# A change to a kernel

A Trainium2 kernel in Tile. Each change is traced through the code before it is run; then its result is given, and at the end why.

## The inputs

From the reference program:

~~~python
D_MODEL = 2048
BATCH = 1
SEQ = 512
DEPTH = 1
CHUNK = 64
N_META = 16
HEAD_DIM = 128
SB_HEADS = 8
FOX_HEADS = 8
SB_WIDTH = SB_HEADS * HEAD_DIM
FOX_WIDTH = FOX_HEADS * HEAD_DIM
MIX_WIDTH = SB_WIDTH + FOX_WIDTH
C_IN = 3 * SB_WIDTH + 4 * FOX_WIDTH + FOX_HEADS
Q_BLOCK = 128
PEER_HEADS = 8
PEER_TOPK = 16
N_KEYS = 128
N_EXPERTS = N_KEYS * N_KEYS
D_KEY = 256
PEER_BLOCK = 128
EPS = 1e-6
kernel_name = "hymba_sbfox_peer_block"
_drawn_inputs = setup_inputs
def setup_inputs(seed: int = 0) -> dict:
    key = jax.random.key(seed)
    ks = jax.random.split(key, 15)
    f32 = jnp.float32
    nrm = lambda k, shape, s: jax.random.normal(k, shape, f32) * s
    gain = lambda k, shape: 1.0 + 0.02 * jax.random.normal(k, shape, f32)
    return {
        "x": nrm(ks[0], (BATCH, SEQ, D_MODEL), 1.0),
        "meta_tokens": nrm(ks[1], (N_META, D_MODEL), 1.0),
        "norm_mix": gain(ks[2], (DEPTH, D_MODEL)),
        "w_in": nrm(ks[3], (DEPTH, D_MODEL, C_IN), D_MODEL ** -0.5),
        "b_forget": jax.random.uniform(ks[4], (DEPTH, FOX_HEADS), f32, 1.0, 4.0),
        "fox_q_gain": gain(ks[5], (DEPTH, HEAD_DIM)),
        "fox_k_gain": gain(ks[6], (DEPTH, HEAD_DIM)),
        "sb_out_gain": gain(ks[7], (DEPTH, SB_WIDTH)),
        "fox_out_gain": gain(ks[8], (DEPTH, FOX_WIDTH)),
        "w_out": nrm(ks[9], (DEPTH, MIX_WIDTH, D_MODEL), MIX_WIDTH ** -0.5),
        "norm_ffn": gain(ks[10], (DEPTH, D_MODEL)),
        "peer_w_query": nrm(ks[11], (DEPTH, D_MODEL, PEER_HEADS * D_KEY), D_MODEL ** -0.5),
        "peer_sub_keys": nrm(ks[12], (DEPTH, PEER_HEADS, 2, N_KEYS, D_KEY // 2), (D_KEY // 2) ** -0.5),
        "peer_u": nrm(ks[13], (DEPTH, N_EXPERTS, D_MODEL), D_MODEL ** -0.5),
        "peer_v": nrm(ks[14], (DEPTH, N_EXPERTS, D_MODEL), PEER_HEADS ** -0.5),
    }
def setup_inputs(seed=0):
    import zlib
    import numpy as np
    out = dict(_drawn_inputs(seed))
    spreads = {}
    factors = {'fox_q_gain': 4.804,
     'fox_k_gain': 4.974,
     'sb_out_gain': 8.268,
     'fox_out_gain': 15.421,
     'norm_ffn': 8.418}
    for name, (base, spread) in spreads.items():
        noise = np.random.default_rng([zlib.crc32(name.encode()), seed]).standard_normal(out[name].shape)
        drawn = base * np.exp(spread * noise) if base else spread * noise
        out[name] = __import__('jax').numpy.asarray(drawn.astype(out[name].dtype))
    for name, factor in factors.items():
        out[name] = (out[name] * factor).astype(out[name].dtype)
    return out
~~~

## The kernel

This version passes the check below. Parts that the changes do not touch are left out, as marked.

~~~python
import math
from contextlib import ExitStack
import concourse.bass as bass
import concourse.tile as tile
from concourse import mybir
from concourse.masks import make_identity
from concourse._compat import with_exitstack
F32 = mybir.dt.float32
F32R = mybir.dt.float32r
F16 = mybir.dt.float16
BF16 = mybir.dt.bfloat16
I32 = mybir.dt.int32
U32 = mybir.dt.uint32
AF = mybir.ActivationFunctionType
OP = mybir.AluOpType
AX = mybir.AxisListType
PSUM = bass.MemoryType.PSUM
DRAM = bass.MemoryType.DRAM
P = 128
T = 512
NM = 16
S = T + NM
D = 2048
KD = D // P
NH = 8
NTB = T // P
TOPK = 16
PH = 8
TD0 = 128
TD = T - TD0
NDB = TD // P
EPS = 1e-6
NEG = -1e30
H = D // 2
GB = 32
NGB = TD // GB
GSC = 2.0 ** 15
NPRE = 32
GWAIT = 16
JC = 4
LEAD = 4
class Lanes:
    def __init__(self):
        self.q = {}
    def add(self, lane, gen, wait, m=False):
        self.q.setdefault(lane, []).append([gen, wait, m])
    def busy(self, lane):
        return bool(self.q.get(lane))
    def _step(self, lane):
        t = self.q[lane][0]
        try:
            t[1], t[2] = next(t[0])
        except StopIteration:
            self.q[lane].pop(0)
            return True
        return False
# ... lines 57 to 69 left out
    def catch_up(self, lane, n):
        while len(self.q.get(lane, ())) > n:
            self._step(lane)
    def drain(self):
        while any(self.q.values()):
            for lane in list(self.q):
                if self.q[lane]:
                    self._step(lane)
@with_exitstack
def hymba_peer(ctx: ExitStack, tc: tile.TileContext, xT, w_in, w_fl, b_fg, g_mix, g_q, g_k, g_merge,
               w_out, g_ffn, w_q, keysT, uT, u, v, out, dbg=None):
    nc = tc.nc
    dbg = dbg or {}
    def pool(name, bufs=1, **kw):
        return tc.tile_pool(name=name, bufs=bufs, **kw)
# ... lines 85 to 90 left out
    g_scr = scr.tile([NGB, P, P, GB], F32, name="g_scr")
    a_scr = scr.tile([NPRE, P, TD], F32, name="a_scr")
    h_scr = scr.tile([T, D], F32, name="h_scr")
    nc.scalar.preload_act_table_set("natural_log_exp_and_others")
    ident = cst.tile([P, P], F32, name="ident")
    make_identity(nc, ident)
    identb = cst.tile([P, P], BF16, name="identb")
# ... lines 98 to 102 left out
    ones = cst.tile([P, P], F32, name="ones")
    nc.vector.memset(ones, 1.0)
    eps = cst.tile([P, 1], F32, name="eps")
    nc.vector.memset(eps, EPS)
    tmpc = tmpp.tile([P, P], F32, name="tmpc")
    nones = fc.tile([P, P], F32R, name="nones")
    nc.vector.memset(tmpc, -1.0)
    nc.vector.tensor_copy(nones, tmpc)
    ntri = fc.tile([P, P], F32R, name="ntri")
    tmpd = tmpp.tile([P, P], F32, name="tmpd")
    nc.gpsimd.affine_select(tmpd, tmpc, pattern=[[-1, P]], compare_op=OP.is_ge, fill=0.0,
                            base=0, channel_multiplier=1)
    nc.vector.tensor_copy(ntri, tmpd)
    msb = fc.tile([P, 2 * P], BF16, name="msb")
    nc.gpsimd.memset(msb, 0.0)
    nc.gpsimd.affine_select(msb, msb, pattern=[[1, 2 * P]], compare_op=OP.is_gt, fill=NEG,
                            base=-P, channel_multiplier=-1)
    mfx = fc.tile([P, P], BF16, name="mfx")
    nc.gpsimd.memset(mfx, 0.0)
    nc.gpsimd.affine_select(mfx, mfx, pattern=[[-1, P]], compare_op=OP.is_ge, fill=NEG,
                            base=0, channel_multiplier=1)
    sel = fc.tile([NH, NH], F32R, name="sel")
    self32 = tmpp.tile([NH, NH], F32, name="self32")
    nc.vector.memset(self32, -1.0)
    nc.gpsimd.affine_select(self32, self32, pattern=[[-1, NH]], compare_op=OP.is_equal, fill=0.0,
                            base=0, channel_multiplier=1)
    nc.vector.tensor_copy(sel, self32)
    iota16 = cst.tile([P, TOPK], F32, name="iota16")
    nc.gpsimd.iota(iota16, pattern=[[1, TOPK]], base=0, channel_multiplier=0,
                   allow_small_or_imprecise_dtypes=True)
    iotar = tmpp.tile([P, P], F32, name="iotar")
    nc.gpsimd.iota(iotar, pattern=[[1, P]], base=0, channel_multiplier=0,
                   allow_small_or_imprecise_dtypes=True)
    iotah = cst.tile([P, P], F16, name="iotah")
    nc.vector.tensor_copy(iotah, iotar)
    tmp.close()
    gmix = cst.tile([P, KD], F32, name="gmix")
    gffn = cst.tile([P, KD], F32, name="gffn")
    gmer = cst.tile([P, KD], F32, name="gmer")
    gq = cst.tile([P, 1], F32, name="gq")
    gqs = cst.tile([P, 1], F32, name="gqs")
    scale = 1.0 / math.sqrt(P)
    gk = cst.tile([P, 1], F32, name="gk")
    bfg = cst.tile([NH, 1], F32, name="bfg")
    def rsqrt(pl, ss, n, shape, tag):
        def tl(n):
            if callable(pl):
                return pl(shape, F32, n + tag)
            return pl.tile(shape, F32, name=n + tag, tag=n, bufs=1)
# ... lines 152 to 158 left out
        nc.vector.scalar_tensor_tensor(t, va, -0.5, t, op0=OP.mult, op1=OP.mult)
        nc.vector.scalar_tensor_tensor(y, t, 1.5, y, op0=OP.add, op1=OP.mult)
        return y
    def split(hi, lo, src, lo_eng=None):
        nc.scalar.copy(hi, src)
        (lo_eng or nc.vector).tensor_tensor(lo, src, hi.bitcast(F32), op=OP.subtract)
    lanes = Lanes()
    ordered = {mybir.EngineType.PE, mybir.EngineType.Pool}
    stx = ExitStack()
# ... lines 168 to 171 left out
    def pj(name):
        return psF.tile([P, 512], F32, name=name, tag="pj", bufs=4)
    def pmisc(name):
        return psF.tile([P, 512], F32, name=name, tag="m", bufs=1)
    def project(wsrc, hh, hl, ranges, nm, lo_eng=None, ps=None, hfs=(0, 1)):
        ps = ps or [pj(f"pj_{nm}_{i}") for i in range(len(ranges))]
        for hf in hfs:
            wr = wp.tile([P, KD // 2, P], F32, name=f"wr_{nm}_{hf}", tag="wr", bufs=2)
            nc.sync.dma_start(wr, wsrc[:, hf * 8:hf * 8 + 8, :])
            for qd in range(2):
                wh = wp.tile([P, 4, P], F32R, name=f"wh_{nm}_{hf}{qd}", tag="wh", bufs=4)
                wl = wp.tile([P, 4, P], F32R, name=f"wl_{nm}_{hf}{qd}", tag="wl", bufs=4)
                split(wh, wl, wr[:, qd * 4:qd * 4 + 4, :], lo_eng)
                for kk in range(4):
                    k = hf * 8 + qd * 4 + kk
                    for n, (wt, ht) in enumerate(((wh, hh), (wh, hl), (wl, hh))):
                        for i, (lo, hi) in enumerate(ranges):
                            nc.tensor.matmul(ps[i][:, :hi - lo], wt[:, kk, :], ht[k][:, lo:hi],
                                             start=(k == 0 and n == 0), stop=(k == KD - 1 and n == 2))
                lanes.piece()
        return ps
    with ExitStack() as fctx:
        rawx = ExitStack()
        raw = rawx.enter_context(pool("raw", 16))
        KV = [(0, 264), (264, 528)]
        QR = [(NM, S)]
        raws = [None] * 16
        with ExitStack() as actx:
            at = actx.enter_context(pool("at", 2))
            qk = actx.enter_context(pool("qk", 1))
            def t2(shape, dtype, name):
                return at.tile(shape, dtype, name=name, tag="t2", bufs=15)
            hh, hl = [], []
            flr = raw.tile([P, KD, NH], F32, name="flr", tag="raw")
            flh = raw.tile([P, KD, NH], F32R, name="flh", tag="raw")
            fll = raw.tile([P, KD, NH], F32R, name="fll", tag="raw")
            ssq = raw.tile([P, S], F32, name="ssq", tag="raw")
            rstd = raw.tile([P, S], F32, name="rstd", tag="rstd", bufs=1)
            fps = [psZ.tile([P, 512], F32, name=f"pfl{i}", tag="z") for i in range(2)]
            q0 = pj("pq0")
            wq0 = {}
            for k in range(KD):
                if k % 8 == 0:
                    wr = wp.tile([P, KD // 2, P], F32, name=f"wr_q0_{k}", tag="wr", bufs=2)
                x = raw.tile([P, S], F32, name=f"xr{k}", tag="raw")
# ... lines 217 to 219 left out
                if k % 8 == 0:
                    for y in range(k, k + 8, 4):
                        nc.sync.dma_start(wr[:, y - k:y - k + 4, :], w_in[0][:, y:y + 4, :])
                        if y == 0:
                            nc.sync.dma_start(flr, w_fl)
                if k % 4 == 0:
                    wh = wp.tile([P, 4, P], F32R, name=f"wh_q0_{k}", tag="wh", bufs=4)
                    wl = wp.tile([P, 4, P], F32R, name=f"wl_q0_{k}", tag="wl", bufs=4)
# ... lines 228 to 232 left out
                if k == 0:
                    nc.gpsimd.tensor_copy(ssq, sq)
                else:
                    nc.gpsimd.tensor_tensor(ssq, ssq, sq, op=OP.add)
                xg = t2([P, S], F32, f"xg{k}")
                nc.vector.tensor_scalar(xg, x, gmix[:, k:k + 1], None, op0=OP.mult)
                a = big.tile([P, S], F32R, name=f"hh{k}", tag="hh")
                b = big.tile([P, S], F32R, name=f"hl{k}", tag="hl")
                split(a, b, xg)
                hh.append(a)
                hl.append(b)
                for n, (wt, ft, ht) in enumerate(((wh, flh, a), (wh, flh, b), (wl, fll, a))):
                    se = dict(start=(k == 0 and n == 0), stop=(k == KD - 1 and n == 2))
# ... lines 246 to 248 left out
            for t, src in ((gq, g_q), (gk, g_k), (bfg, b_fg), (gmer, g_merge), (gffn, g_ffn)):
                nc.sync.dma_start(t, src)
            nc.vector.tensor_scalar(gqs, gq, scale, None, op0=OP.mult)
            for i, (lo, hi) in enumerate(KV):
                pm = pj(f"pss{i}")
# ... lines 254 to 258 left out
            fb_ = raw.tile([NH, S], F32, name="fb", tag="raw")
# ... lines 260 to 262 left out
            fa_ = raw.tile([NH, S], F32, name="fa", tag="raw")
# ... lines 264 to 268 left out
            fc_ = raw.tile([NH, S], F32, name="fc", tag="raw")
            nc.vector.tensor_tensor_scan(fc_, fb_, fa_, 0.0, op0=OP.mult, op1=OP.add)
            fch = qk.tile([NH, S], F32R, name="fch")
            fcl = qk.tile([NH, S], F32R, name="fcl")
            split(fch, fcl, fc_)
            ssg = [raw.tile([P, T], F32, name=f"ssg{i}", tag="ssm", bufs=2) for i in range(2)]
            def qk_tiles(h):
                r = {}
                for nm, w in (("q", T), ("k", S)):
                    r[nm + "h"] = at.tile([P, w], F32R, name=f"{nm}h{h}", tag=nm + "h")
                    r[nm + "l"] = at.tile([P, w], F32R, name=f"{nm}l{h}", tag=nm + "l")
                return r
            def v_natural(c, ps, vh, vl):
                vt = t2([P, S], F32, f"vt{c}")
                for i, (lo, hi) in enumerate(KV):
                    nc.vector.tensor_tensor(vt[:, lo:hi], ps[i][:, :264], rstd[:, lo:hi], op=OP.mult)
                def g():
                    pm = pmisc(f"pv{c}").rearrange("p (b d) -> p b d", d=P)
                    for b in range(4):
                        nc.tensor.transpose(pm[:, b, :], vt[:, NM + b * P:NM + b * P + P], ident)
                    split(vh[:, :4, :], vl[:, :4, :], pm)
                    yield 1, True
                    pm = pmisc(f"pvm{c}")
                    nc.tensor.transpose(pm[:NM, :P], vt[:, :NM], ident)
                    split(vh[:NM, 4, :], vl[:NM, 4, :], pm[:NM, :P])
                return g()
            def v_tiles(c):
                lanes.catch_up("att", 1)
                return (at.tile([P, 5, P], F32R, name=f"vh{c}", tag="vh"),
                        at.tile([P, 5, P], F32R, name=f"vl{c}", tag="vl"))
            def finish_head(c, po):
                r = raw.tile([P, T], F32, name=f"o{c}", tag="raw")
                raws[c] = r
                nc.scalar.copy(r, po)
                sg = ssg[c // 8]
                if c % 8 == 0:
                    nc.gpsimd.tensor_tensor(sg, r, r, op=OP.mult)
                else:
                    sq = t2([P, T], F32, f"osq{c}")
                    nc.gpsimd.tensor_tensor(sq, r, r, op=OP.mult)
                    nc.gpsimd.tensor_tensor(sg, sg, sq, op=OP.add)
            def pass3(ah, al, bh, bl):
                return ((ah, bh), (ah, bl), (al, bh))
            units = [(P, 512, [(2, 0, 256), (3, 256, 256)]), (P, 384, [(1, 0, 128)]),
                     (P, 512, [(0, 0, 0)]), (NM, 512, [(4, 0, 0)])]
            def sb_att(c, q, vh, vl):
                zs, sps, wts = {}, {}, {}
                po = []
                def zmm(ui):
                    rows, w, blks = units[ui]
                    z = zs[ui] = psZ.tile([P, 512], F32, name=f"z{c}_{ui}", tag="z")
                    for bi, (b, off, t0) in enumerate(blks):
                        ks = slice(NM + b * P, NM + b * P + P) if b < 4 else slice(0, NM)
                        n = T - t0
                        for pi, (kk, qq) in enumerate(pass3(q["kh"], q["kl"], q["qh"], q["ql"])):
# ... lines 324 to 326 left out
                        if b < 4:
                            mw = 256 if b == 3 else 128
                            nc.tensor.matmul(z[:, off:off + mw], identb, msb[:, 256 - mw:],
                                             start=False, stop=True, skip_group_check=True)
# ... lines 331 to 334 left out
                    nc.vector.scalar_tensor_tensor(a[:rows, :w], z[:rows, :w], 0.0, a[:rows, :w],
                                                   op0=OP.max, op1=OP.add)
                    sh = t2([P, 512], F32R, f"sh{c}_{ui}")
                    sl = t2([P, 512], F32R, f"sl{c}_{ui}")
# ... lines 339 to 363 left out
                def av(ui):
                    rows, w, blks = units[ui]
                    if ui == 0:
                        po.append(psF.tile([P, 512], F32, name=f"po{c}", tag="o", bufs=1))
                    wh, wl = wts[ui]
                    for bi, (b, off, t0) in enumerate(blks):
                        n = T - t0
                        for pi, (vv, ww) in enumerate(pass3(vh[:rows, b, :], vl[:rows, b, :], wh, wl)):
                            f = ui == 0 and bi == 0 and pi == 0
                            nc.tensor.matmul(po[0][:, t0:], vv, ww[:rows, off:off + n],
                                             start=f, stop=True, skip_group_check=not f)
# ... lines 375 to 393 left out
            def sb_head(h):
                c = h
                q = qk_tiles(c)
                ps = project(w_in[h], hh, hl, QR, f"sq{h}") if h else [q0]
                x = t2([P, T], F32, f"xq{c}")
                nc.vector.scalar_tensor_tensor(x, ps[0], scale, rstd[:, NM:], op0=OP.mult, op1=OP.mult)
                split(q["qh"], q["ql"], x)
                ps = project(w_in[8 + h], hh, hl, KV, f"sk{h}")
                x = t2([P, S], F32, f"xk{c}")
                for i, (lo, hi) in enumerate(KV):
                    nc.vector.tensor_tensor(x[:, lo:hi], ps[i][:, :264], rstd[:, lo:hi], op=OP.mult)
                split(q["kh"], q["kl"], x)
                ps = project(w_in[16 + h], hh, hl, KV, f"sv{h}")
                vh, vl = v_tiles(c)
                lanes.add("misc", v_natural(c, ps, vh, vl), 1, True)
                lanes.add("att", sb_att(c, q, vh, vl), 1)
            def fox_norm(h, nm, ps, rng, gn, q):
                off = rng[0][0]
# ... lines 412 to 419 left out
                def g():
                    for i, (lo, hi) in enumerate(rng):
                        w = hi - lo
                        x, sq = xs[i]
                        pm = pmisc(f"pn{nm}{h}{i}")
                        nc.tensor.matmul(pm[:, :w], ones, sq[:, :w], start=True, stop=True)
                        y = rsqrt(t2, pm[:, :w], P, [P, w], f"{nm}{h}{i}")
                        nc.vector.scalar_tensor_tensor(x[:, :w], x[:, :w], gn, y, op0=OP.mult, op1=OP.mult)
                        split(q[nm + "h"][:, lo - off:hi - off], q[nm + "l"][:, lo - off:hi - off], x[:, :w])
                        if i + 1 < len(rng):
                            yield 1, True
                return g()
            def fox_att(h, q, vh, vl):
                c = 8 + h
                pts = [[at.tile([P, T - b * P], F32R, name=f"p{x}{c}{b}", tag=f"p{x}{b}", bufs=1)
                        for b in range(4)] for x in "hl"]
                pmt = [t2([NM, T], F32R, f"pm{x}{c}") for x in "hl"]
                pns = {}
                def zmm(tb):
                    wd = NM + P * (tb + 1)
                    rngs = [(0, wd)] if wd <= 512 else [(0, 272), (272, wd)]
                    zs = []
                    for ri, (lo, hi) in enumerate(rngs):
                        z = psZ.tile([P, 512], F32, name=f"fz{c}{tb}{ri}", tag="z")
# ... lines 444 to 453 left out
                    mx = at.tile([P, 4], F32, name=f"mx{c}{tb}", tag="mx", bufs=4)
                    for ri, (lo, hi) in enumerate(rngs):
                        nc.vector.reduce_max(mx[:, ri:ri + 1], zs[ri][:, :hi - lo], axis=AX.X)
                    if len(rngs) == 2:
                        nc.vector.tensor_tensor(mx[:, 0:1], mx[:, 0:1], mx[:, 1:2], op=OP.max)
                    nc.vector.tensor_scalar(mx[:, 2:3], mx[:, 0:1], -1.0, None, op0=OP.mult)
                    sm = at.tile([P, 4], F32, name=f"sm{c}{tb}", tag="sm", bufs=4)
                    pn = pns[tb] = t2([P, S], F32, f"pn{c}{tb}")
                    for ri, (lo, hi) in enumerate(rngs):
                        nc.scalar.activation(pn[:, lo:hi], zs[ri][:, :hi - lo], AF.Exp, bias=mx[:, 2:3],
                                             accum_out=sm[:, ri:ri + 1])
                    if len(rngs) == 2:
                        nc.vector.tensor_tensor(sm[:, 0:1], sm[:, 0:1], sm[:, 1:2], op=OP.add)
                    nc.vector.reciprocal(sm[:, 2:3], sm[:, 0:1])
                    nc.vector.tensor_scalar(pn[:, :wd], pn[:, :wd], sm[:, 2:3], None, op0=OP.mult)
                def tr(tb):
                    pn = pns[tb]
                    pm = pmisc(f"pt{c}{tb}") if tb < 3 else psZ.tile([P, 512], F32, name=f"pt{c}{tb}", tag="z")
                    for b in range(tb + 1):
                        nc.tensor.transpose(pm[:, b * P:b * P + P], pn[:, NM + b * P:NM + b * P + P], ident)
                    for b in range(tb + 1):
                        o = (tb - b) * P
                        split(pts[0][b][:, o:o + P], pts[1][b][:, o:o + P], pm[:, b * P:b * P + P])
                zmm(0)
                zmm(1)
                yield 2, True
                tr(0)
                zmm(2)
                yield 1, True
                tr(1)
                yield 1, True
                tr(2)
                zmm(3)
                yield 2, True
                tr(3)
                pm = pmisc(f"ptm{c}")
                for tb in range(NTB):
                    nc.tensor.transpose(pm[:NM, tb * P:tb * P + P], pns[tb][:, :NM], ident)
                split(pmt[0], pmt[1], pm[:NM, :])
                yield 2, False
                po = psF.tile([P, 512], F32, name=f"po{c}", tag="o", bufs=1)
                for b in (4, 0, 1, 2, 3):
                    rows = NM if b == 4 else P
                    t0 = 0 if b == 4 else b * P
                    ph, pl_ = (pmt[0], pmt[1]) if b == 4 else (pts[0][b], pts[1][b])
                    for pi, (vv, ww) in enumerate(pass3(vh[:rows, b, :], vl[:rows, b, :], ph, pl_)):
                        f = b == 4 and pi == 0
                        nc.tensor.matmul(po[:, t0:], vv, ww, start=f, stop=True, skip_group_check=not f)
                finish_head(c, po)
            def fox_head(h):
                c = 8 + h
                q = qk_tiles(c)
                for nm, ct, rng, gn in (("q", 24 + h, QR, gqs), ("k", 32 + h, KV, gk)):
                    ps = project(w_in[ct], hh, hl, rng, f"f{nm}{h}")
                    lanes.add("misc", fox_norm(h, nm, ps, rng, gn, q), 1, True)
                ps = project(w_in[40 + h], hh, hl, KV, f"fv{h}")
                vh, vl = v_tiles(c)
                lanes.add("misc", v_natural(c, ps, vh, vl), 1, True)
                lanes.add("att", fox_att(h, q, vh, vl), 1)
            def gate(h, ge):
                ps = project(w_in[48 + h], hh, hl, QR, f"fg{h}")
                nc.vector.tensor_tensor(ge, ps[0], rstd[:, NM:], op=OP.mult)
                nc.scalar.activation(ge, ge, AF.Exp, scale=-1.0)
                nc.vector.tensor_scalar(ge, ge, 1.0, None, op0=OP.add)
                nc.vector.reciprocal(ge, ge)
                nc.gpsimd.tensor_tensor(raws[8 + h], raws[8 + h], ge, op=OP.mult)
            for h in range(NH):
                sb_head(h)
            for h in range(NH):
                fox_head(h)
            for h in range(4):
                gate(h, t2([P, T], F32, f"ge{h}"))
            lanes.drain()
        fcx.close()
        pr = ctx.enter_context(pool("pr", 1, side="right"))
        hbn = pr.tile([P, D], F32, name="hbn")
        acc = pr.tile([P, D], F32, name="acc")
        g0 = pr.tile([P, P], F32, name="g0")
        dots = pr.tile([P, 2, PH, TOPK], F32, name="dots")
        coef = pr.tile([P, PH, TOPK], F32, name="coef")
        idx0 = pr.tile([P, P], I32, name="idx0")
        bh, bl = [], []
        with ExitStack() as mctx:
            mg = mctx.enter_context(pool("mg", 16))
            mt = mctx.enter_context(pool("mt", 2))
            mh, ml = [None] * KD, [None] * KD
            def merge(i):
                ps = psF.tile([P, 512], F32, name=f"pgs{i}", tag="o", bufs=1)
                nc.tensor.matmul(ps, ones, ssg[i], start=True, stop=True)
                rs = rsqrt(mt, ps, NH * P, [P, T], f"g{i}")
                for h in range(NH):
                    c = i * 8 + h
                    m = mt.tile([P, T], F32, name=f"mx{c}", tag="mx", bufs=2)
                    nc.vector.scalar_tensor_tensor(m, raws[c], gmer[:, c:c + 1], rs, op0=OP.mult, op1=OP.mult)
                    mh[c] = mg.tile([P, T], F32R, name=f"mh{c}", tag="mh")
                    ml[c] = raw.tile([P, T], F32R, name=f"ml{c}", tag="raw")
                    split(mh[c], ml[c], m)
                    yield 1, False
            lanes.add("mrg", merge(0), 0)
            for h in range(4, NH):
                gate(h, mt.tile([P, T], F32, name=f"ge{h}", tag="ge"))
            lanes.drain()
            for _ in merge(1):
                pass
            ss2 = mt.tile([P, T], F32, name="ss2", bufs=1)
            def residual(c, ps):
                x = mt.tile([P, T], F32, name=f"xres{c}", tag="mx", bufs=2)
                nc.sync.dma_start(x, xT[:, c, NM:])
                r = mt.tile([P, T], F32, name=f"h2_{c}", tag="h2")
                nc.vector.tensor_tensor(r, ps[0], x, op=OP.add)
                hg = mt.tile([P, T], F32, name=f"hg{c}", tag="hg", bufs=1)
                nc.vector.tensor_scalar(hg, r, gffn[:, c:c + 1], None, op0=OP.mult)
                a = big.tile([P, T], F32R, name=f"bh{c}", tag="hh")
                b = big.tile([P, T], F32R, name=f"bl{c}", tag="hl")
                split(a, b, hg)
                bh.append(a)
                bl.append(b)
                if c == 0:
                    nc.gpsimd.tensor_tensor(ss2, r, r, op=OP.mult)
                else:
                    sq = mt.tile([P, T], F32, name=f"s2q{c}", tag="ge")
                    nc.gpsimd.tensor_tensor(sq, r, r, op=OP.mult)
                    nc.gpsimd.tensor_tensor(ss2, ss2, sq, op=OP.add)
                def g():
                    pm = pmisc(f"ph{c}")
                    for b in range(NTB):
                        nc.tensor.transpose(pm[:, b * P:b * P + P], r[:, b * P:b * P + P], ident)
                    hn = mt.tile([P, T], F32, name=f"hn{c}", tag="hn", bufs=1)
                    nc.scalar.copy(hn, pm)
                    nc.sync.dma_start(h_scr.rearrange("(b p) (c d) -> c p b d", p=P, d=P)[c],
                                      hn.rearrange("p (b d) -> p b d", d=P))
                    yield 1, True
                    pm = pmisc(f"phg{c}")
                    nc.tensor.transpose(pm[:, :P], hg[:, :P], ident)
                    nc.scalar.copy(hbn[:, c * P:c * P + P], pm[:, :P])
                lanes.add("misc", g(), 1, True)
            first = [project(w_out[c], mh, ml, [(0, T)], f"wo{c}", hfs=(0,)) for c in range(3)]
            for c in range(KD):
                ps = project(w_out[c], mh, ml, [(0, T)], f"wo{c}", ps=first[c] if c < 3 else None,
                             hfs=(1,) if c < 3 else (0, 1))
                residual(c, ps)
            lanes.drain()
            ssf = big.tile([P, T], F32, name="ssf", tag="ssf", bufs=1)
            nc.gpsimd.tensor_copy(ssf, ss2)
        rawx.close()
        hbd = ctx.enter_context(pool("hbd", 1, side="right"))
        dh = [hbd.tile([P, TD], F32R, name=f"dh{k}") for k in range(KD)]
        dl = [hbd.tile([P, TD], F32R, name=f"dl{k}") for k in range(KD)]
        rtx = ExitStack()
        rtp = rtx.enter_context(pool("rtp", 1, side="right"))
        rt = [rtp.tile([P, 4, P], F32, name=f"rt{b}") for b in range(NDB)]
        res = rtp.tile([P, NTB, 3, P], F32, name="res")
        nc.sync.dma_start(acc, h_scr[:P, :])
        with ExitStack() as qctx:
            qp = qctx.enter_context(pool("qp", 2))
            rcol = qp.tile([P, NTB], F32, name="rcol", bufs=1)
            def norm2():
                ps = psF.tile([P, 512], F32, name="ps2", tag="o", bufs=1)
                nc.tensor.matmul(ps, ones, ssf, start=True, stop=True)
                rsf = rsqrt(lambda sh, dt, n: qp.tile(sh, dt, name=n, **(
                    dict(tag="rsf", bufs=1) if n == "rs_yf" else dict(tag="oh"))), ps, D, [P, T], "f")
                yield 2, True
                pm = pmisc("prs").rearrange("p (b t) -> p b t", t=P)
                for b in range(NTB):
                    nc.tensor.transpose(pm[:, b, :], rsf[:, b * P:b * P + P], ident)
                nc.vector.tensor_copy(rcol, pm[:, :, 0])
                nc.scalar.activation(hbn, hbn, AF.Copy, scale=rcol[:, 0:1])
                for k in range(KD):
                    yield 3, False
                    x = qp.tile([P, TD], F32, name=f"hd{k}", tag="hd")
                    nc.gpsimd.tensor_tensor(x, bh[k][:, TD0:].bitcast(F32), bl[k][:, TD0:].bitcast(F32),
                                            op=OP.add)
                    nc.gpsimd.tensor_tensor(x, x, rsf[:, TD0:], op=OP.mult)
                    split(dh[k], dl[k], x, nc.gpsimd)
            lanes.add("nrm", norm2(), 1)
            def topk(h, sc):
                v1 = qp.tile([P, NTB, 2, TOPK], F32, name=f"v1_{h}", tag="v1")
                i1 = qp.tile([P, NTB, 2, TOPK], U32, name=f"i1_{h}", tag="i1")
                lists = [(b, p) for b in range(NTB) for p in range(2)]
                for b, p in lists:
                    nc.vector.max(v1[:, b, p, 0:8], sc[p][:, b, :])
                for b, p in lists:
                    nc.vector.max_index(i1[:, b, p, 0:8], v1[:, b, p, 0:8], sc[p][:, b, :])
                for b, p in lists:
                    nc.vector.match_replace(sc[p][:, b, :], v1[:, b, p, 0:8], sc[p][:, b, :], -3e38)
                for b, p in lists:
                    nc.vector.max(v1[:, b, p, 8:16], sc[p][:, b, :])
                for b, p in lists:
                    nc.vector.max_index(i1[:, b, p, 8:16], v1[:, b, p, 8:16], sc[p][:, b, :])
                cd = qp.tile([P, NTB, TOPK, TOPK], F32, name=f"cd_{h}", tag="cd", bufs=1)
                bv = qp.tile([P, NTB, TOPK], F32, name=f"bv_{h}", tag="bv")
                bj = qp.tile([P, NTB, TOPK], U32, name=f"bj_{h}", tag="bj")
                for b in range(NTB):
                    nc.vector.tensor_tensor(cd[:, b], v1[:, b, 0, :].unsqueeze(2).to_broadcast([P, TOPK, TOPK]),
                                            v1[:, b, 1, :].unsqueeze(1).to_broadcast([P, TOPK, TOPK]), op=OP.add)
                cf = [cd[:, b].rearrange("p a b -> p (a b)") for b in range(NTB)]
                for b in range(NTB):
                    nc.vector.max(bv[:, b, 0:8], cf[b])
                for b in range(NTB):
                    nc.vector.max_index(bj[:, b, 0:8], bv[:, b, 0:8], cf[b])
                for b in range(NTB):
                    nc.vector.match_replace(cf[b], bv[:, b, 0:8], cf[b], -3e38)
                for b in range(NTB):
                    nc.vector.max(bv[:, b, 8:16], cf[b])
                for b in range(NTB):
                    nc.vector.max_index(bj[:, b, 8:16], bv[:, b, 8:16], cf[b])
                ab = qp.tile([P, 2, NTB * TOPK], U32, name=f"ab_{h}", tag="ab")
                bjf = bj.rearrange("p a b -> p (a b)")
                nc.vector.tensor_scalar(ab[:, 0], bjf, 4, None, op0=OP.logical_shift_right)
                nc.vector.tensor_scalar(ab[:, 1], bjf, 15, None, op0=OP.bitwise_and)
                abf = qp.tile([P, 2, NTB * TOPK], F32, name=f"abf_{h}", tag="abf")
                nc.vector.tensor_copy(abf, ab)
                i1f = qp.tile([P, NTB, 2, TOPK], F32, name=f"i1f_{h}", tag="i1f")
                nc.vector.tensor_copy(i1f, i1)
                hs = slice(h * TOPK, h * TOPK + TOPK)
                for p in range(2):
                    oh = qp.tile([P, NTB * TOPK, TOPK], F32, name=f"oh_{h}{p}", tag="oh")
                    nc.vector.tensor_tensor(oh, abf[:, p].unsqueeze(2).to_broadcast([P, NTB * TOPK, TOPK]),
                                            iota16.unsqueeze(1).to_broadcast([P, NTB * TOPK, TOPK]),
                                            op=OP.is_equal)
                    ohv = oh.rearrange("p (b k) m -> p b k m", b=NTB)
                    nc.vector.tensor_tensor(ohv, ohv,
                                            i1f[:, :, p, :].unsqueeze(2).to_broadcast([P, NTB, TOPK, TOPK]),
                                            op=OP.mult)
                    nc.vector.reduce_sum(res[:, :, p, hs], ohv, axis=AX.X)
                gx = qp.tile([P, NTB, TOPK], F32, name=f"gx_{h}", tag="gx")
                nc.vector.tensor_tensor(gx, bv, bv[:, :, 0:1].to_broadcast([P, NTB, TOPK]), op=OP.subtract)
                nc.scalar.activation(gx, gx, AF.Exp)
                gs = qp.tile([P, 2, NTB], F32, name=f"gs_{h}", tag="gs")
                nc.vector.reduce_sum(gs[:, 0], gx, axis=AX.X)
                nc.vector.reciprocal(gs[:, 1], gs[:, 0])
                nc.vector.tensor_tensor(res[:, :, 2, hs], gx, gs[:, 1].unsqueeze(2).to_broadcast([P, NTB, TOPK]),
                                        op=OP.mult)
            def score(c, qt, key, scs):
                z = psZ.tile([P, 512], F32, name=f"zs{c}", tag="z")
                for b in range(NTB):
                    nc.tensor.matmul(z[:, b * P:b * P + P], qt[:, b * P:b * P + P], key, start=True, stop=True)
                sc = qp.tile([P, NTB, P], F32, name=f"sc{c}", tag="sc", bufs=3)
                for b in range(NTB):
                    nc.scalar.activation(sc[:, b, :], z[:, b * P:b * P + P], AF.Copy, scale=rcol[:, b:b + 1])
                scs.append(sc)
                if len(scs) == 2:
                    topk(c // 2, scs)
                return
                yield
            for h in range(PH):
                scs = []
                for p in range(2):
                    c = 2 * h + p
                    key = qp.tile([P, P], F32, name=f"key{c}", tag="key")
                    nc.sync.dma_start(key, keysT[:, c, :])
                    ps = project(w_q[c], bh, bl, [(0, T)], f"wq{c}", nc.gpsimd)
                    qt = qp.tile([P, T], F32, name=f"qt{c}", tag="qt")
                    nc.scalar.copy(qt, ps[0])
                    lanes.add("misc", score(c, qt, key, scs), 1)
            lanes.drain()
    bigx.close()
    order = [(x, h * TOPK + i) for h in range(PH) for x in range(2) for i in range(TOPK)]
    rows = {}
    def fetch(n):
        if n < len(order):
            x, s = order[n]
            r = rows[n] = gt.tile([P, D], F32, name=f"gr{x}_{s}", tag="gr")
            nc.gpsimd.indirect_dma_start(
                out=r, out_offset=None, in_=(u, v)[x],
                in_offset=bass.IndirectOffsetOnAxis(ap=idx0[:, s:s + 1], axis=0))
    def consume(n):
        x, s = order[n]
        h, i = divmod(s, TOPK)
        if n == 0:
            fetch(0)
            fetch(1)
        fetch(n + 2)
        r = rows.pop(n)
        for y in range(2):
            c = slice(y * H, y * H + H)
            if x == 0:
                nc.vector.scalar_tensor_tensor(r[:, c], r[:, c], 1.0, hbn[:, c], op0=OP.mult, op1=OP.mult,
                                               accum_out=dots[:, y, h, i:i + 1])
            else:
                nc.vector.scalar_tensor_tensor(acc[:, c], r[:, c], coef[:, h, i:i + 1], acc[:, c],
                                               op0=OP.mult, op1=OP.add)
        if x == 0 and i == TOPK - 1:
            nc.vector.tensor_tensor(coef[:, h, :], dots[:, 0, h, :], dots[:, 1, h, :], op=OP.add)
            nc.scalar.activation(coef[:, h, :], coef[:, h, :], AF.Gelu)
            nc.vector.tensor_tensor(coef[:, h, :], coef[:, h, :], g0[:, h * TOPK:h * TOPK + TOPK], op=OP.mult)
    nwork = len(order)
    done = [0, 0.0]
    def advance(n):
        done[1] += n
        want = min(nwork, int(nwork * done[1] / (0.985 * (2 * P + 2 * (P - NPRE)))))
        while done[0] < want:
            consume(done[0])
            done[0] += 1
    dn = ctx.enter_context(pool("dn", 1))
    vs = ctx.enter_context(pool("vs", 2))
    def dense_a(j):
        ps = psZ.tile([P, 512], F32, name=f"pa{j}", tag="z")
        project(uT[j], dh, dl, [(0, TD)], f"u{j}", nc.gpsimd, ps=[ps])
        g = dn.tile([P, TD], F32, name=f"ga{j}", tag="ga", bufs=2)
        nc.scalar.activation(g, ps[:, :TD], AF.Gelu)
        return g
    gpl = rtx.enter_context(pool("gpl", 1, side="right"))
    def slots():
        nc.vector.scalar_tensor_tensor(idx0, res[:, 0, 0, :], float(P), res[:, 0, 1, :],
                                       op0=OP.mult, op1=OP.add)
        nc.vector.tensor_copy(g0, res[:, 0, 2, :])
        for b in range(NDB):
            pm = pmisc(f"prt{b}")
            for j in range(3):
                nc.tensor.transpose(pm[:, j * P:j * P + P], res[:, b + 1, j, :], ident)
            nc.vector.tensor_copy(rt[b][:, 0:2, :].rearrange("p a b -> p (a b)"), pm[:, :2 * P])
            g16 = gpl.tile([P, P], F16, name=f"g16_{b}", tag="g16")
# ... lines 767 to 771 left out
        for blk in range(NGB):
            st = gpl.tile([P, P, GB], F32, name=f"stg{blk}", tag="stg", bufs=2)
            for q4 in range(GB // 4):
                ohs = []
                for q in range(4):
                    t = blk * GB + q4 * 4 + q
                    b, c = divmod(t, P)
                    oi = gpl.tile([P, P], F16, name=f"oi{t}", tag="oi", bufs=8)
                    nc.vector.tensor_scalar(oi, iotah, rt[b][:, 0, c:c + 1], None, op0=OP.is_equal)
                    oj = gpl.tile([P, 2, P], F16, name=f"oj{t}", tag="oj", bufs=8)
                    for x in range(2):
# ... lines 783 to 794 left out
            nc.sync.dma_start(g_scr[blk], st)
    lanes.add("g", slots(), GWAIT, True)
    for j in range(LEAD + 1, NPRE):
        nc.sync.dma_start(a_scr[j], dense_a(j))
    lanes.drain()
    mnx.close()
    rtx.close()
# ... lines 802 to 805 left out
    accd = [vp.tile([P, D], F32, name=f"accd{b}", bufs=1) for b in range(NDB)]
# ... lines 807 to 809 left out
    for c in range(P // JC):
        for half in range(2):
            for jj in range(JC):
                if jj % 2 == 0:
                    ja = c * JC + half * 2 + jj // 2 + LEAD
                    if LEAD < ja < P:
                        items.append(("A" if ja >= NPRE else "R", ja))
                items.append(("V", c * JC + jj, half))
    g4, ga, wu, wv, pp, po = {}, {}, {}, {}, {}, {}
    def kind(t):
        return items[t][0] if 0 <= t < len(items) else ""
    def load(t):
        if t >= len(items):
            return
        k, j = items[t][:2]
        if k != "V":
            if k == "R":
                ga[j] = dn.tile([P, TD], F32, name=f"gb{j}", tag="gb", bufs=2)
                nc.sync.dma_start(ga[j], a_scr[j])
            else:
                wu[j] = [wp.tile([P, KD // 2, P], F32, name=f"wr_u{j}_{x}", tag="wr", bufs=2) for x in range(2)]
                for x in range(2):
                    nc.sync.dma_start(wu[j][x], uT[j][:, x * 8:x * 8 + 8, :])
        else:
            half = items[t][2]
            wv[j, half] = vs.tile([P, H], F32, name=f"vr{half}_{j}", tag="vr", bufs=3)
            nc.sync.dma_start(wv[j, half], v_view[j][:, half * H:half * H + H])
    def load_g(t):
        if kind(t) and kind(t) in "AR" and items[t][1] % 4 == 0:
            j = items[t][1]
            g4[j // 4] = vs.tile([P, NGB, 4, GB], F32, name=f"g4_{j}", tag="g4")
            nc.sync.dma_start(g4[j // 4], g_view[:, :, j:j + 4, :])
    def split_u(j):
        r = []
        for x in range(4):
            wh = wp.tile([P, 4, P], F32R, name=f"wh_u{j}_{x}", tag="wh", bufs=4)
            wl = wp.tile([P, 4, P], F32R, name=f"wl_u{j}_{x}", tag="wl", bufs=4)
            split(wh, wl, wu[j][x // 2][:, x % 2 * 4:x % 2 * 4 + 4, :], nc.gpsimd)
            r.append((wh, wl))
        wu[j] = r
    def split_v(j, half, eng):
        r = []
        for n in range(2):
            vh = vs.tile([P, 512], F32R, name=f"vh{half}{n}_{j}", tag="vh", bufs=4)
            vl = vs.tile([P, 512], F32R, name=f"vl{half}{n}_{j}", tag="vl", bufs=4)
            split(vh, vl, wv[j, half][:, n * 512:n * 512 + 512], eng)
            r.append((vh, vl))
        wv[j, half] = r
    def mm_u(j):
        ps = ga[j] = psZ.tile([P, 512], F32, name=f"pa{j}", tag="z")
        for k in range(KD):
            wh, wl = wu[j][k // 4]
            for n, (wt, ht) in enumerate(((wh, dh), (wh, dl), (wl, dh))):
                nc.tensor.matmul(ps[:, :TD], wt[:, k % 4, :], ht[k], start=(k == 0 and n == 0),
                                 stop=(k == KD - 1 and n == 2))
        del wu[j]
    def mm_v(j, half):
        jj = j % JC
        if jj == 0:
            po["now"] = [[psO.tile([P, 512], F32, name=f"pv{j}{half}{n}{b}", tag=f"pv{n}{b}")
# ... lines 870 to 879 left out
    def add_up(j, half):
        c = j // JC
        for n in range(2):
            for b in range(NDB):
                lo = half * H + n * 512
                a = accd[b][:, lo:lo + 512]
                nc.vector.tensor_tensor(a, a, po["now"][n][b], op=OP.add)
                if c == P // JC - 1:
                    nc.sync.dma_start(out[TD0 + b * P:TD0 + b * P + P, lo:lo + 512], a)
    def main_loop():
# ... lines 890 to 898 left out
        for t in range(len(items) + 1):
            load_g(t + 3)
            load(t + 4)
            prev = items[t - 1] if t else ("",)
            if prev[0] == "V" and prev[1] % JC == JC - 1:
                add_up(*prev[1:])
            if prev[0] == "A":
                g = dn.tile([P, TD], F32, name=f"ga{prev[1]}", tag="ga", bufs=2)
                nc.scalar.activation(g, ga[prev[1]][:, :TD], AF.Gelu)
                ga[prev[1]] = g
            if kind(t + 1) == "V":
                split_v(*items[t + 1][1:], nc.gpsimd if items[t + 1][1] + LEAD < NPRE else None)
            if prev[0] and prev[0] in "AR":
                j = prev[1]
# ... lines 913 to 915 left out
                ph = vp.tile([P, TD], F32R, name=f"ph{j}", tag="ph", bufs=LEAD + JC - 1)
                pl_ = vp.tile([P, TD], F32R, name=f"pl{j}", tag="pl", bufs=LEAD + JC - 1)
                nc.scalar.copy(ph, g)
                pp[j] = ph, pl_
            if t < len(items):
                advance({"A": 2, "V": 1, "R": 0}[kind(t)] if t > LEAD else 0)
            if prev[0] and prev[0] in "AR":
                nc.vector.tensor_tensor(pl_, g, ph.bitcast(F32), op=OP.subtract)
# ... lines 924 to 935 left out
def arrays_of(i):
# ... lines 937 to 940 left out
    a["xT"] = c(x.T.reshape(KD, P, S).transpose(1, 0, 2))
    w = np.asarray(i["w_in"])[0]
    a["w_in"] = c(w[:, :56 * P].reshape(KD, P, 56, P).transpose(2, 1, 0, 3))
    a["w_fl"] = c(w[:, 56 * P:].reshape(KD, P, NH).transpose(1, 0, 2))
    a["b_fg"] = c(np.asarray(i["b_forget"])[0].reshape(NH, 1))
# ... lines 946 to 950 left out
    a["g_ffn"] = c(np.asarray(i["norm_ffn"])[0].reshape(KD, P).T)
    a["w_q"] = c(np.asarray(i["peer_w_query"])[0].reshape(KD, P, 16, P).transpose(2, 1, 0, 3))
    a["keysT"] = c(np.asarray(i["peer_sub_keys"])[0].reshape(16, P, P).transpose(2, 0, 1))
    uu = np.asarray(i["peer_u"])[0]
# ... lines 955 to 958 left out
def kernel(**inputs):
# ... lines 960 to 965 left out
    for name, a in arrays.items():
        feeds[f"in_{name}_dram"] = a
        args[name] = nc.dram_tensor(f"in_{name}_dram", a.shape, mybir.dt.from_np(a.dtype),
                                    kind="ExternalInput").ap()
    args["out"] = nc.dram_tensor("out_0_dram", (T, D), F32, kind="ExternalOutput").ap()
# ... lines 971 to 975 left out
~~~

## The check

Each version is built for the chip and then run in the instruction-level simulator with its race detector on. The run must end, and the outputs must be finite and agree with the reference within bounds. A version can fail by a data race, a semaphore race, a deadlock, NaN or inf, wrong values, a read of memory that it has not written, or a refusal by the build. The simulator fills memory that was never written with NaN and refuses most reads of bytes that still belong to an earlier tile. Tile gives a tile its slot at its first write; tiles of one tag take their slots in the order in which the code first writes them, while other ready work may be reordered; a deadlock over slots is found when the kernel is built. The race detector takes semaphore waits and drains, with what follows from them, as order. Queue order serves between TensorE's matmuls and transposes, except in the row-tile case below; on another engine it does not order a compute instruction's write after an earlier compute instruction's read, whatever the distance. It also counts as data races, when nothing orders them, two engines on one PSUM bank and 32-partition quadrant, reads included; two matmuls from different row tiles of one tiling mode into one bank and quadrant; and two Pool instructions in which different Q7 cores both read or both write the same 16 partitions, the cores being counted from each operand's start partition. A wait on an engine's compute instruction covers its earlier compute instructions. Most reads of SBUF or PSUM bytes last written under another tensor's name are refused, padding included.

## Change 1, to the kernel above

~~~diff
--- before.py
+++ after.py
@@ -511,12 +511,12 @@
                 lanes.add("misc", v_natural(c, ps, vh, vl), 1, True)
                 lanes.add("att", fox_att(h, q, vh, vl), 1)
             def gate(h, ge):
-                ps = project(w_in[48 + h], hh, hl, QR, f"fg{h}")
+                ps = project(w_in[48 + h], hh, hl, QR, f"fg{h}", nc.gpsimd)
                 nc.vector.tensor_tensor(ge, ps[0], rstd[:, NM:], op=OP.mult)
                 nc.scalar.activation(ge, ge, AF.Exp, scale=-1.0)
                 nc.vector.tensor_scalar(ge, ge, 1.0, None, op0=OP.add)
                 nc.vector.reciprocal(ge, ge)
-                nc.gpsimd.tensor_tensor(raws[8 + h], raws[8 + h], ge, op=OP.mult)
+                nc.vector.tensor_tensor(raws[8 + h], raws[8 + h], ge, op=OP.mult)
             for h in range(NH):
                 sb_head(h)
             for h in range(NH):
@@ -592,6 +592,7 @@
                 ps = project(w_out[c], mh, ml, [(0, T)], f"wo{c}", ps=first[c] if c < 3 else None,
                              hfs=(1,) if c < 3 else (0, 1))
                 residual(c, ps)
+            q0p = project(w_q[0], bh, bl, [(0, T)], "wq0", hfs=(0,))
             lanes.drain()
             ssf = big.tile([P, T], F32, name="ssf", tag="ssf", bufs=1)
             nc.gpsimd.tensor_copy(ssf, ss2)
@@ -702,10 +703,11 @@
                     c = 2 * h + p
                     key = qp.tile([P, P], F32, name=f"key{c}", tag="key")
                     nc.sync.dma_start(key, keysT[:, c, :])
-                    ps = project(w_q[c], bh, bl, [(0, T)], f"wq{c}", nc.gpsimd)
+                    ps = project(w_q[c], bh, bl, [(0, T)], f"wq{c}", nc.gpsimd if c else None,
+                                 ps=None if c else q0p, hfs=(0, 1) if c else (1,))
                     qt = qp.tile([P, T], F32, name=f"qt{c}", tag="qt")
                     nc.scalar.copy(qt, ps[0])
-                    lanes.add("misc", score(c, qt, key, scs), 1)
+                    lanes.add("misc", score(c, qt, key, scs), 1 if c else 2)
             lanes.drain()
     bigx.close()
     order = [(x, h * TOPK + i) for h in range(PH) for x in range(2) for i in range(TOPK)]
~~~

### Trace

1. The diff, hunk by hunk.
 - `gate`: the low-part subtract of the weight split moves from VectorE to Pool (`lo_eng=nc.gpsimd`); the product into `raws[8 + h]` moves from Pool to VectorE. Tags: wr, wh, wl, pj, raw, and t2 or ge for `ge`.
 - After the `w_out` loop: `q0p = project(w_q[0], bh, bl, [(0, T)], "wq0", hfs=(0,))`, one pj bank, k = 0..7, before `lanes.drain()`.
 - Query loop: c = 0 takes `ps=q0p, hfs=(1,)`, VectorE split; the others are as before.
 - `score` for c = 0 is added with wait 2 in place of 1.

2. Operands of the gate split on Pool. `split` runs `tensor_tensor(lo, src, hi.bitcast(F32), op=subtract)` with src = wr (SBUF), hi = wh (SBUF), lo = wl (SBUF). No operand is in PSUM, which Pool cannot reach. The query projections already run the same call with the same shapes [P, 4, P]. Legal.

3. The product on VectorE: inputs `raws[8+h]` and `ge`, both SBUF and 128 partitions from 0, so they share a start quadrant. `raws[8+h]` is written by `nc.scalar.copy(r, po)` in `finish_head`, and read by Pool for the squares. Does the in-place VectorE write pass the Pool read unordered? Tile tracks WAR across engines and emits the wait. Previously Pool to Pool needed the same record. Closed by that tracking.

4. Is `raws[8+h]` set when `gate(h)` is traced? gate 0..3 run after all fox_head calls, but `fox_att` for head 7 may still be in lane "att". `v_tiles` calls `catch_up("att", 1)` before adding, so at most heads 6 and 7 remain; gates 0..3 touch raws[8..11]. Gates 4..7 come after `lanes.drain()`. The diff alters none of these indices.

5. Does `ssg[1]` still take ungated values? `finish_head` issues the squares before the gate in program order, and the write now on VectorE waits for Pool's read. Same values.

6. Early projection: are bh, bl complete for k = 0..7? `residual(c, ps)` appends synchronously, so after the loop both lists have 16 entries. `ht[k][:, lo:hi]` with lo, hi = 0, 512 reads bh[k] of [P, T]. The reads follow the writes from `split(a, b, hg)` by tracked dependency.

7. Accumulation flags. Half 0: k = 0, n = 0 has start=True; k = 7 leaves stop False. Half 1: k = 8..15, start False, stop True at k = 15, n = 2. Each of 16 k enters once, three passes. Does another start land in that bank between? Tag "pj" has bufs=4. After q0p, the next pj request is for c = 1, made after c = 0 has finished its half. Between the two stand `norm2` (tag "o") and `pmisc` tiles, each in its own bank. Closed by the tag order.

8. Slots of pj. `first` holds three tiles, then c = 3 takes the fourth; c = 4 takes the slot of first[0], read by residual(0). All sixteen are read by `tensor_tensor(r, ps[0], x)` before q0p, so q0p waits only on residual 12. No cycle: those reads are already issued.

9. wr, wh, wl. Half 0 of w_q[0]: one wr (2 slots), two wh and two wl (4 slots each). Their readers, splits and matmuls, are complete in that call; nothing is carried to half 1. Names: `wr_wq0_0` comes from the first call, `wr_wq0_1` from the second. `hfs` and `ps` are parameters of `project`; `ps = ps or [...]` with a one-element list keeps q0p, and None for c > 0 allocates.

10. Pieces during the new call: `lanes.piece()` runs twice, advancing "misc" generators of residual 15. Those read r and hg, tiles of mt tags "h2" and "hg" (bufs 2 and 1). The projection itself takes no mt tile; `lanes.drain()` then finishes whatever is left, with mctx still open. Closed.

11. Pool lifetimes. q0p sits in psF, opened outside mctx and qctx; wp likewise serves later stages, and bh/bl are in `big`, closed by `bigx.close()` after the query stage. `ssf` in `big` has its own tag. No reader outlives its pool. The mg/mt memory reused by later pools is not touched by q0p.

12. Timing of pieces in c = 0: half 1 gives two pieces, not four. `norm2` is added with wait 1 and must have written `rcol` before `score(0)` reads it. Is the order guaranteed? `piece` is left out. norm2 first step issues rsf; its second step, after `yield 2, True`, writes `rcol`. With four pieces previously norm2 was well past that; now two pieces from c = 0, then score(0) has wait 2, so pieces of c = 1 come first.

13. Counting waits as pieces: norm2 wait 1 steps at piece 1 or 2, then wait 2 steps at piece 3 or 4. score(0), added after piece 2 with wait 2, steps at piece 4 or 5. If both fall on piece 4, lane order decides: "misc" was created before "nrm" in the dict, which could let score trace first. Under one uniform count, norm2 runs at 1 and 3 with score at 4, or at 2 and 4 with score at 5. Norm2 stays ahead either way, by one piece, unless the m flag limits the pieces to one step; both first entries of norm2 and score carry m False, while the norm2 second step carries True.

14. If m limits to one such step per piece, norm2 alone holds an m step in this stage, so nothing delays it. The wait of 2 exactly restores the margin. The deciding method is left out, so some doubt remains.

15. Weighing: the riskiest new access is score(0) reading `rcol`, closed as far as printed lines show by `1 if c else 2`. Flags, slots and lifetimes close. The forecast is a pass.

Verdict before the run: it passes the check (chance of passing: 85 in 100).

### Result

The version passed the check.

## Why change 1 passed

A near version read memory that it had not written, or went out of bounds:

~~~text
RuntimeError: Attempt to read data for sbuf tensor rcol_10694 (id: 1714) accessed memory that's potentially conflicting with
  - ml6_8882 (line 549, id: 1345)
~~~

From that version to this one:

~~~diff
--- before.py
+++ after.py
@@ -512,10 +512,10 @@
                 lanes.add("att", fox_att(h, q, vh, vl), 1)
             def gate(h, ge):
-                ps = project(w_in[48 + h], hh, hl, QR, f"fg{h}")
+                ps = project(w_in[48 + h], hh, hl, QR, f"fg{h}", nc.gpsimd)
                 nc.vector.tensor_tensor(ge, ps[0], rstd[:, NM:], op=OP.mult)
                 nc.scalar.activation(ge, ge, AF.Exp, scale=-1.0)
                 nc.vector.tensor_scalar(ge, ge, 1.0, None, op0=OP.add)
                 nc.vector.reciprocal(ge, ge)
-                nc.gpsimd.tensor_tensor(raws[8 + h], raws[8 + h], ge, op=OP.mult)
+                nc.vector.tensor_tensor(raws[8 + h], raws[8 + h], ge, op=OP.mult)
             for h in range(NH):
                 sb_head(h)
@@ -708,5 +708,5 @@
                     qt = qp.tile([P, T], F32, name=f"qt{c}", tag="qt")
                     nc.scalar.copy(qt, ps[0])
-                    lanes.add("misc", score(c, qt, key, scs), 1)
+                    lanes.add("misc", score(c, qt, key, scs), 1 if c else 2)
             lanes.drain()
     bigx.close()
~~~

The change leaves c = 0 with `hfs=(1,)`. `project` calls `lanes.piece()` once per `qd`, so only 2 pieces run between `lanes.add("nrm", norm2(), 1)` and the adding of `score(0)`, where the kernel before the change had 4.

`score` reads `rcol[:, b:b + 1]` as its scale. `norm2` writes it with `nc.vector.tensor_copy(rcol, pm[:, :, 0])`, only in its second step, after `yield 2, True`. The rule, from the check's text and the code, is that the write must be issued before the read. Tile derives dependencies from accesses in traced order, so a read traced first has no writer to wait for.

Suppose a wait of n means the nth following piece (`piece` is left out, so this is likely). Then `norm2` steps at pieces 1 and 3. With wait 1 `score(0)` also falls on piece 3, and lane "misc" was created before "nrm", so the read comes first. With `1 if c else 2` it falls on piece 4, after the write.

The near version has wait 1. Its message names `rcol` as read while its bytes still belong to `ml6`, a `raw` tile released by `rawx.close()`. Of the lines that differ, only the wait bears on `rcol`. The gate edits move a subtract and a product between engines with unchanged operands.

On a chip. No chip run of this version is shown, and a pass in the simulator leaves that open.

The trace in hindsight. The forecast was right. Steps 12 and 13 decided it: they found the `rcol` order and the line that keeps it.

Step 13 is false in "at 2 and 4 with score at 5": if wait 1 means the second piece, wait 2 means the third, so `norm2` ends at 2 + 3 = 5 and `score(0)` also falls on 2 + 3 = 5. That is a tie, so "Norm2 stays ahead either way" fails for that count.

Step 14 is false in "exactly restores the margin": before the change `score(0)` fell on piece 5 against 3, two pieces; now it is 4 against 3, one piece.

Steps 13 and 14 rested on the left-out `piece`. The pass settles their doubt about order in the simulator.

To carry over. When a projection is split so that part of it runs earlier, count the `lanes.piece()` calls left before each generator that reads another lane's result, and check that the writing step is still traced first, with lane order deciding ties.
